# A change to a kernel

A Trainium2 kernel in Tile. Each change is traced through the code before it is run; then its result is given, and at the end why.

## The inputs

From the reference program:

~~~python
D_MODEL = 1024
BATCH = 1
SEQ = 256
DEPTH = 2
GRID_W = 64
CTX_LEN = 256
N_HEADS_NA = 8
HEAD_DIM_NA = 64
D_NA = N_HEADS_NA * HEAD_DIM_NA
WIN_R = 8
WIN_C = 16
Q_BLK_C = 16
HALO_C = Q_BLK_C + WIN_C
N_HEADS_SSD = 8
HEAD_DIM_SSD = 64
D_SSD = N_HEADS_SSD * HEAD_DIM_SSD
N_GROUPS_SSD = 2
D_STATE = 128
D_CONV = 5
CHUNK = 128
DT_MIN = 1e-3
DT_MAX = 1e-1
ROPE_BASE = 10000.0
D_MIX = D_NA + D_SSD
GN = N_GROUPS_SSD * D_STATE
CONV_CH = D_SSD + 2 * GN
OFF_K = D_NA
OFF_V = 2 * D_NA
OFF_Z = 3 * D_NA
OFF_XBC = OFF_Z + D_SSD
OFF_DT = OFF_XBC + CONV_CH
D_IN_PROJ = OFF_DT + 2 * N_HEADS_SSD
D_FF = 2816
N_EXPERTS = 8
TOP_K = 2
D_FF_EXPERT = 3584
N_DENSE = (DEPTH + 1) // 2
N_MOE = DEPTH // 2
DEEPNORM_ALPHA = (2.0 * DEPTH) ** 0.25
DEEPNORM_BETA = (8.0 * DEPTH) ** -0.25
LN_EPS = 1e-5
RMS_EPS = 1e-5
kernel_name = 'hybrid_natten_ssd_moe_deepnorm_dit'
_drawn_inputs = setup_inputs
def setup_inputs(seed: int = 0) -> dict:
    key = jax.random.key(seed)
    ks = jax.random.split(key, 24)
    f32 = jnp.float32
    nrm = lambda k, shape, s: jax.random.normal(k, shape, f32) * s
    dt0 = jnp.exp(jax.random.uniform(ks[11], (DEPTH, 2, N_HEADS_SSD), f32, math.log(DT_MIN), math.log(DT_MAX)))
    return {
        'x': nrm(ks[0], (BATCH, SEQ, D_MODEL), 1.0),
        'c': nrm(ks[1], (BATCH, D_MODEL), 1.0),
        'ctx': nrm(ks[2], (BATCH, CTX_LEN, D_MODEL), 1.0),
        'c_ctx': nrm(ks[3], (D_MODEL,), 1.0),
        'w_mod': nrm(ks[4], (DEPTH, D_MODEL, 6 * D_MODEL), 0.5 * D_MODEL ** -0.5),
        'b_mod': nrm(ks[5], (DEPTH, 6 * D_MODEL), 0.01),
        'w_in': nrm(ks[6], (DEPTH, D_MODEL, D_IN_PROJ), D_MODEL ** -0.5),
        'w_out': nrm(ks[7], (DEPTH, D_MIX, D_MODEL), DEEPNORM_BETA * D_MIX ** -0.5),
        'na_rpb': nrm(ks[8], (DEPTH, N_HEADS_NA, 2 * WIN_R - 1, 2 * WIN_C - 1), 0.1),
        'conv_w': nrm(ks[9], (DEPTH, D_CONV, CONV_CH), D_CONV ** -0.5),
        'conv_b': nrm(ks[10], (DEPTH, CONV_CH), 0.01),
        'dt_bias': dt0 + jnp.log(-jnp.expm1(-dt0)),
        'a_log': jnp.log(jax.random.uniform(ks[12], (DEPTH, 2, N_HEADS_SSD), f32, 1.0, 16.0)),
        'd_skip': 1.0 + nrm(ks[13], (DEPTH, N_HEADS_SSD), 0.01),
        'ssd_norm_w': 1.0 + nrm(ks[14], (DEPTH, D_SSD), 0.01),
        'ln_g': 1.0 + nrm(ks[15], (DEPTH, 2, D_MODEL), 0.01),
        'ln_b': nrm(ks[16], (DEPTH, 2, D_MODEL), 0.01),
        'ffn_w_gate': nrm(ks[17], (N_DENSE, D_MODEL, D_FF), D_MODEL ** -0.5),
        'ffn_w_up': nrm(ks[18], (N_DENSE, D_MODEL, D_FF), D_MODEL ** -0.5),
        'ffn_w_down': nrm(ks[19], (N_DENSE, D_FF, D_MODEL), DEEPNORM_BETA * D_FF ** -0.5),
        'router_w': nrm(ks[20], (N_MOE, D_MODEL, N_EXPERTS), D_MODEL ** -0.5),
        'moe_w_gate': nrm(ks[21], (N_MOE, N_EXPERTS, D_MODEL, D_FF_EXPERT), D_MODEL ** -0.5),
        'moe_w_up': nrm(ks[22], (N_MOE, N_EXPERTS, D_MODEL, D_FF_EXPERT), D_MODEL ** -0.5),
        'moe_w_down': nrm(ks[23], (N_MOE, N_EXPERTS, D_FF_EXPERT, D_MODEL), DEEPNORM_BETA * D_FF_EXPERT ** -0.5),
    }
def setup_inputs(seed=0):
    import zlib
    import numpy as np
    out = dict(_drawn_inputs(seed))
    spreads = {}
    factors = {'b_mod': 3.467, 'na_rpb': 8.0, 'conv_b': 7.844, 'd_skip': 8.0, 'ssd_norm_w': 7.823}
    for name, (base, spread) in spreads.items():
        noise = np.random.default_rng([zlib.crc32(name.encode()), seed]).standard_normal(out[name].shape)
        drawn = base * np.exp(spread * noise) if base else spread * noise
        out[name] = __import__('jax').numpy.asarray(drawn.astype(out[name].dtype))
    for name, factor in factors.items():
        out[name] = (out[name] * factor).astype(out[name].dtype)
    return out
~~~

## The kernel

This version passes the check below. Parts that the changes do not touch are left out, as marked.

~~~python
import itertools
import math
from contextlib import ExitStack
import numpy as np
import concourse.bass as bass
import concourse.tile as tile
from concourse import mybir
F32 = mybir.dt.float32
F32R = mybir.dt.float32r
I32 = mybir.dt.int32
AF = mybir.ActivationFunctionType
OP = mybir.AluOpType
AX = mybir.AxisListType
PSUM = bass.MemoryType.PSUM
DRAM = bass.MemoryType.DRAM
P = 128
D = 1024
NK = D // P
# ... lines 19 to 21 left out
HD = 64
# ... lines 23 to 28 left out
NE = 8
FE = 3584
OFF_K, OFF_V, OFF_Z, OFF_X, OFF_DT = 512, 1024, 1536, 2048, 3072
RW = 94
RHD = 8 * 7
# ... lines 34 to 42 left out
    cols.append(np.concatenate([mask, mask], axis=0))
# ... lines 44 to 55 left out
    cols.append(np.tile(np.arange(256, dtype=np.float32), (P, 1)))
# ... lines 57 to 63 left out
class Build:
# ... lines 65 to 68 left out
        self.uid = 0
        self.filler = []
# ... lines 71 to 74 left out
    def pool(self, es, name, bufs, space=None, side=None):
        kw = dict(name=name, bufs=bufs, reuse_waits="tile")
# ... lines 77 to 83 left out
    def bank(self, nm="acc"):
        self.uid += 1
        tag = self.tags.get(nm, "A")
        return self.ps.tile([P, 512], F32, tag=tag, bufs=self.banks[tag], name=f"{nm}{self.uid}")
    def tbank(self, nm="tr"):
        self.uid += 1
        tag = self.tags.get(nm, "T")
        return self.ps.tile([P, 512], F32, tag=tag, bufs=self.banks[tag], name=f"{nm}{self.uid}")
    def use_banks(self, banks, tags):
        self.esps.close()
        self.banks, self.tags = banks, tags
        self.ps = self.pool(self.esps, "ps", 2, PSUM)
# ... lines 96 to 99 left out
    def split_unit(self, src, shape, nm="u"):
        nc = self.nc
        self.uid += 1
        hi = self.sp.tile(shape, F32R, tag="whi", name=f"{nm}h{self.uid}")
        lo = self.sp.tile(shape, F32R, tag="wlo", name=f"{nm}l{self.uid}")
# ... lines 105 to 112 left out
    def tick(self):
        while self.filler:
            try:
                next(self.filler[0])
                return
            except StopIteration:
                self.filler.pop(0)
    @staticmethod
    def drain(g):
        for _ in g:
            pass
# ... lines 124 to 152 left out
        self.ident = cA[:, C_ID:C_ID + P]
        self.le, self.lt = cA[:, C_LE:C_LE + P], cA[:, C_LT:C_LT + P]
        self.ge, self.gt = cA[:, C_GE:C_GE + P], cA[:, C_GT:C_GT + P]
        self.one = cA[:, C_ONE:C_ONE + P]
# ... lines 157 to 165 left out
        tp = self.tbank()
# ... lines 167 to 171 left out
        tp = self.tbank()
# ... lines 173 to 178 left out
        self.grow = [self.dram.tile([2, 2, D], F32, name=f"grow{l}") for l in range(2)]
# ... lines 180 to 185 left out
            rows = tmp.tile([96, P], F32, name="rows")
# ... lines 187 to 236 left out
        tp = self.tbank()
# ... lines 238 to 253 left out
        ws, keys, units = [], None, None
# ... lines 255 to 264 left out
        sums = lambda q: self.step_sums(ws[q])
# ... lines 266 to 308 left out
        tp = self.tbank()
        nc.tensor.transpose(tp[:16, :P], gc, self.ident)
        gr = pool.tile([16, P], F32, tag="gr", name=f"gr{self.uid}")
# ... lines 312 to 328 left out
    def modulate(self, src, s, j, A, Bc, m, pooled=False):
# ... lines 330 to 341 left out
    def to_mT(self, *args):
        self.drain(self.to_mT_steps(*args))
# ... lines 344 to 357 left out
        W = RHD * RW + 1
        flat = self.rscr[l].rearrange("(c x) -> c x", x=W)
        src = a["na_rpb"][l, :, 4:11, :].rearrange("h r m -> h (r m)").partition_broadcast(64)
# ... lines 361 to 386 left out
    def fm_unit(self, src, m, t0, t1, width=P):
        mhi, mlo = m
        wh, wl = self.split_unit(src, [P, NK, width])
        ps = self.bank("fm")
# ... lines 391 to 396 left out
        def go(o, tt, kp, u):
            tk = slice(tt * P, (tt + 1) * P)
            self.mm3(o, [((mhi[:, 2 * kp + i, tk], mlo[:, 2 * kp + i, tk]),
                          (u[0][:, i, :], u[1][:, i, :])) for i in range(2)],
                     kp == order[0], kp == order[-1])
# ... lines 402 to 409 left out
        ps = [self.bank("tm") for _ in tts]
# ... lines 411 to 431 left out
        tp = self.tbank()
# ... lines 433 to 448 left out
        for kk in (15, 13, 11, 9, 7, 5, 3):
# ... lines 450 to 456 left out
        tp = self.tbank()
# ... lines 458 to 463 left out
        nc.vector.tensor_copy(lv["cs"].rearrange("p r t h -> p (r t h)"), tp[:, :64])
        nc.vector.tensor_tensor(lv["dte"], dtt, lv["dec"][:, 2:4], op=OP.mult)
        tp = self.tbank()
        nc.tensor.transpose(tp[:64, :P], lv["cs"].rearrange("p r t h -> p (r t h)"), self.ident)
        rows = pp.tile([64, P], F32, tag="cth", name=f"csr{l}")
# ... lines 469 to 488 left out
        tt0, nt = 2 * s0, 2 * ns
# ... lines 490 to 508 left out
            rt = pp.tile([P, 256], F32, tag="rt", bufs=1, name=f"rt{l}{ch}")
# ... lines 510 to 519 left out
    def mixer(self, l, m, esm, es_live, mix, fill, before_lat=None, keys=None):
# ... lines 521 to 531 left out
        at = lp.tile([P, 2, 4, 8], F32, name=f"a{l}")
        lv.update(cs=lp.tile([P, 2, 4, 8], F32, name=f"cs{l}"), dec=lp.tile([P, 6, 4, 8], F32, name=f"dec{l}"),
                  dte=lp.tile([P, 2, 4, 8], F32, name=f"dte{l}"))
        cB = lp.tile([P, C_IOTA - C_MASK], F32, name=f"cB{l}")
        cmask = cB[:, 0:64]
        lv.update(cos=cB[:, 64:320], sin=cB[:, 320:576], perm=cB[:, 576:704])
        with ExitStack() as es:
            pp = self.pool(es, f"pp{l}", 2)
            cols = lambda rw, c: rw[:, :, c * P:(c + 1) * P]
            if lat_only:
# ... lines 542 to 550 left out
                affine = before_lat(lp.tile([P, 2, D], F32, tag="xs", name="rows1"))
                for tt, o in self.tm_block(rv, m, [0, 1]):
                    nc.scalar.activation(v[:, tt, :], o, AF.Copy)
                for f in self.filler:
                    self.drain(f)
# ... lines 556 to 565 left out
            lv["xs"] = lp.tile([P, 4, 512], F32, tag="xs", name=f"xs{l}")
# ... lines 567 to 616 left out
    def ssd(self, l, wk, lv, dtt, mix, tts):
        nc = self.nc
        xs, bT, cT, btm = lv["xs"], lv["bT"], lv["cT"], lv["btm"]
        hb = lambda ap: ap[:, :, None].to_broadcast([P, 8, HD])
        dec, dte, cs = lv["dec"], lv["dte"], lv["cs"]
        def chunk_state(tt, r):
            xe = wk.tile([P, 8, HD], F32, tag="xe", name=f"xe{l}{tt}{r}")
            nc.gpsimd.tensor_tensor(xe, xs[:, tt].rearrange("p (h d) -> p h d", h=8),
                                    hb(dte[:, r, tt]), op=OP.mult)
            ps = self.bank("st")
# ... lines 627 to 656 left out
        for tt in tts:
# ... lines 658 to 661 left out
            for g in range(2):
                hs = slice(g * 4, (g + 1) * 4)
# ... lines 664 to 670 left out
                W = wk.tile([P, 4, P], F32, tag="W", bufs=3, name=f"W{l}{tt}{g}")
# ... lines 672 to 715 left out
    def attention(self, l, wk, qT, kT, v, cmask, mix, tts, q0):
# ... lines 717 to 733 left out
        def flip(lat, h, i, p, pT):
            nk = 4 if lat else 2
            tp = self.tbank("pT")
            for kc in range(nk):
                nc.tensor.transpose(tp[:, kc * P:(kc + 1) * P], p[:, kc * P:(kc + 1) * P], self.ident)
            flipped = nc.scalar.activation(pT[:, :nk, i * P:(i + 1) * P],
                                           tp[:, :nk * P].rearrange("p (k q) -> p k q", k=nk), AF.Copy)
            self.flipped = flipped
# ... lines 742 to 761 left out
        for pair in ([0, 1], [2, 3]):
            if pair[0] in tts:
                items += [(pair, h, i) for h in range(8) for i in range(2)]
        sms, ps, pTs = {}, {}, {}
        for n in range(len(items) + 2):
            if n < len(items):
                pair, h, i = items[n]
# ... lines 769 to 775 left out
            if 0 <= n - 1 < len(items):
                pair, h, i = items[n - 1]
# ... lines 778 to 812 left out
    def last_norm(self, xs):
# ... lines 814 to 820 left out
        hs = [slice(half * 512, (half + 1) * 512) for half in range(2)]
# ... lines 822 to 866 left out
    def out_proj(self, l, mx, tts, resid, ot, dst, g, each=False):
        nc, a = self.nc, self.a
        n = len(tts)
        for half in range(2):
            hs = slice(half * 512, (half + 1) * 512)
# ... lines 872 to 890 left out
    def affine(self, x, dst, gb, bb):
        for half in range(2):
            hs = slice(half * 512, (half + 1) * 512)
            self.nc.gpsimd.tensor_tensor(dst[:, hs], x[:, hs], gb[:, hs], op=OP.mult)
            self.nc.gpsimd.tensor_tensor(dst[:, hs], dst[:, hs], bb[:, hs], op=OP.add)
    def ffn(self, m, pf, acc, after_ctx, at_lat, before_last, before_down):
        nc, a = self.nc, self.a
        groups = [(f, min(512, D_FF - f)) for f in range(0, D_FF, 512)]
        def gate_up(rg, ru, c, t0, t1, dst):
            cs = slice(c * P, (c + 1) * P)
            w = t1 - t0
            og = self.fm_unit(rg[:, :, cs], m, t0, t1)
            ou = self.fm_unit(ru[:, :, cs], m, t0, t1)
            self.uid += 1
            sg = pf.tile([P, 512], F32, tag="sg", name=f"sg{self.uid}")
            nc.scalar.activation(sg[:, :w], og, AF.Silu)
            nc.vector.tensor_tensor(sg[:, :w], sg[:, :w], ou, op=OP.mult)
            nc.scalar.activation(dst[0][:, t0:t1], sg[:, :w], AF.Copy)
            nc.vector.tensor_tensor(dst[1][:, t0:t1], sg[:, :w], dst[0][:, t0:t1], op=OP.subtract)
            self.tick()
        def down(rd, nf, hts, tts, first, g=None):
            w = 1024 // nf if nf < 4 else 256
            w = min(w, 512)
            us = []
            if nf < 4:
                us = [self.split_unit(rd[:, :, q * w:(q + 1) * w], [P, nf, w]) for q in range(D // w)]
            order = [(tt, q) for tt in tts for q in range(D // w)] if us else \
                    [(tt, q) for q in range(D // w) for tt in tts]
            u = None
            for n, (tt, q) in enumerate(order):
                hs = slice(q * w, (q + 1) * w)
                if us:
                    u = us[q]
                elif n % len(tts) == 0:
                    u = self.split_unit(rd[:, :, hs], [P, nf, w])
                o = self.bank("fo")[:, :w]
                tk = slice(tt * P, (tt + 1) * P)
                self.mm3(o, [((hh[:, tk], hl[:, tk]), (u[0][:, c, :], u[1][:, c, :]))
                             for c, (hh, hl) in enumerate(hts)], True, True)
                if first:
                    nc.scalar.activation(acc[tt][:, hs], o, AF.Copy)
                elif g is None:
                    nc.vector.tensor_tensor(acc[tt][:, hs], acc[tt][:, hs], o, op=OP.add)
                else:
                    self.uid += 1
                    t = pf.tile([P, 512], F32, tag="sg", name=f"fg{self.uid}")
                    nc.vector.tensor_tensor(t[:, :w], o, g[tt // 2][:, hs], op=OP.mult)
                    nc.vector.tensor_tensor(acc[tt][:, hs], acc[tt][:, hs], t[:, :w], op=OP.add)
        for gi, (f0, n) in enumerate(groups):
# ... lines 940 to 942 left out
            rd = self.raw_tile([P, nf, D], "fd")
            nc.sync.dma_start(rd, a["ffn_w_down"][0, f0:f0 + n, :].rearrange("(k p) f -> p k f", p=P))
            hts = [tuple(pf.tile([P, 512], F32R, tag=f"h{x}", bufs=5, name=f"h{x}{f0}_{c}") for x in "hl")
                   for c in range(nf)]
# ... lines 947 to 980 left out
    def route_weights(self, A, Bc, rwt, pm):
# ... lines 982 to 985 left out
        part = pm.tile([P, 2, NE], F32, name="rpart")
        rs = pm.tile([P, 2, NE], F32, name="rsum")
        pick = pm.tile([P, NE], F32, name="rpick")
# ... lines 989 to 992 left out
        tp = self.tbank()
# ... lines 994 to 997 left out
    def route(self, x, stats, rwt, pm):
        nc = self.nc
        rw, rs, pick, ci = rwt
        self.iota = ci[:, 0:256]
        tri = ci[:, 256:320].rearrange("p (a b) -> p a b", a=NE)
        T = lambda shape, nm, dt=F32: pm.tile(shape, dt, name=nm)
        with ExitStack() as e2:
            pr = self.pool(e2, "rt", 1)
            hT = pr.tile([P, NK, 256], F32, name="hT")
# ... lines 1007 to 1024 left out
            sel, comb = [T([P, 2, NE], n) for n in ("sel", "comb")]
# ... lines 1026 to 1046 left out
            pc = self.bank("cnt")
            for i in range(2):
                nc.tensor.matmul(pc[:, :NE], self.one, sel[:, i], start=(i == 0), stop=(i == 1))
            pos, cnt = T([P, 2, NE], "pos"), T([P, NE], "cnt")
            self.ranked = nc.vector.tensor_copy(pos.rearrange("p i e -> p (i e)"), pp[:, 0:2 * NE])
            yield sel, comb, pos, cnt
            nc.vector.tensor_copy(cnt, pc[:, :NE])
            nc.vector.tensor_reduce(sc[:, 0], lg, AX.X, OP.max)
            nc.vector.tensor_tensor(comb, lg, bc2(sc[:, 0]), op=OP.subtract)
            nc.scalar.activation(comb, comb, AF.Exp)
            nc.vector.tensor_tensor(comb, comb, sel, op=OP.mult)
            nc.vector.tensor_reduce(sc[:, 1], comb, AX.X, OP.add)
            nc.vector.reciprocal(sc[:, 2], sc[:, 1])
            nc.vector.tensor_tensor(comb, comb, bc2(sc[:, 2]), op=OP.mult)
            self.tap("lg", lg)
            self.tap("comb", comb)
            self.tap("pos", pos)
        yield
    def route_turns(self, rt, pm):
        nc = self.nc
        sel, comb, pos, cnt = rt
        num = self.iota[:, 0:NE]
        T = lambda shape, nm, dt=F32: pm.tile(shape, dt, name=nm)
        key, rank, oh = T([P, NE], "key"), T([P, NE], "rank"), T([P, NE, NE], "oh")
        sq = [P, NE, NE]
        nc.vector.scalar_tensor_tensor(key, cnt, 8.0, num, op0=OP.mult, op1=OP.subtract)
        nc.vector.memset(key[:, 0:1], 1e6)
        nc.vector.tensor_tensor(oh, key[:, None, :].to_broadcast(sq), key[:, :, None].to_broadcast(sq), op=OP.is_gt)
        nc.vector.tensor_reduce(rank, oh, AX.X, OP.add)
        nc.vector.tensor_tensor(oh, rank[:, None, :].to_broadcast(sq), num[:, :, None].to_broadcast(sq),
                                op=OP.is_equal)
        sw, turn = T(sq, "sw"), T([P, NE], "turn", I32)
        nc.vector.tensor_tensor(sw, oh, num[:, None, :].to_broadcast(sq), op=OP.mult)
        nc.vector.tensor_reduce(key, sw, AX.X, OP.add)
        nc.vector.tensor_copy(turn, key)
        by_turn = []
        for n, t in enumerate((sel, comb, pos)):
            v = T([P, 2, NE], f"v{n}")
            for i in range(2):
                nc.vector.tensor_tensor(sw, oh, t[:, i, None, :].to_broadcast(sq), op=OP.mult)
# ... lines 1087 to 1095 stand in the diff
        nc.vector.tensor_copy(rest[:, :NE], few)
# ... lines 1097 to 1114 stand in the diff
            self.odd ^= 1
# ... lines 1116 to 1124 stand in the diff
            sfx = "s"
# ... lines 1126 to 1139 stand in the diff
            tp = self.tbank("xe")
# ... lines 1141 to 1148 stand in the diff
                if m:
                    nc.scalar.activation(xe[:, q * 2 + m, :], o, AF.Identity, scale=A, bias=Bc)
                else:
                    nc.vector.tensor_scalar(xe[:, q * 2 + m, :], o, A, Bc, op0=OP.mult, op1=OP.add)
# ... lines 1153 to 1163 stand in the diff
            nc.vector.tensor_copy(ws, tp[:, 256:257])
# ... lines 1165 to 1226 stand in the diff
                if c == 0:
                    nc.scalar.activation(y, o, AF.Copy)
                else:
                    nc.vector.tensor_tensor(y, y, o, op=OP.add)
# ... lines 1231 to 1281 stand in the diff
            J[0] = J0
        else:
            first = (0, todo[0]) if todo else ("side", side)
# ... lines 1285 to 1339 stand in the diff
    def run(self):
        es0 = ExitStack()
        with es0:
            self.setup(es0)
            self.body()
            self.esraw.close()
            self.esps.close()
    def body(self):
        nc, a, tc = self.nc, self.a, self.tc
        stop = self.stop
# ... lines 1350 to 1352 left out
        mp = self.pool(esm, "m0", 1, side="right")
        m = (mp.tile([P, NK, 512], F32R, name="mhi0"), mp.tile([P, NK, 512], F32R, name="mlo0"))
        with ExitStack() as e1:
            xp = self.pool(e1, "x0", 1)
            xT = xp.tile([P, NK, 512], F32, name="xT")
            for tt in tts:
                t = xp.tile([P, D], F32, name=f"x0{tt}")
                src = a["ctx"] if tt < 2 else a["x"]
                nc.sync.dma_start(t, src[0, (tt % 2) * P:(tt % 2 + 1) * P, :])
                for j4 in range(2):
                    tp = self.tbank()
                    for jj in range(4):
                        j = j4 * 4 + jj
                        nc.tensor.transpose(tp[:, jj * P:(jj + 1) * P], t[:, j * P:(j + 1) * P], self.ident)
# ... lines 1367 to 1372 left out
        with ExitStack() as eX:
            mixp = self.pool(eX, "mix0", 1)
            mix = {tt: mixp.tile([P, D], F32, name=f"mix0{tt}") for tt in tts}
# ... lines 1376 to 1397 left out
        res.update({tt: rc.tile([P, D], F32, name=f"res{tt}") for tt in (0, 1)})
        A, Bc = self.affine_cols(0, 1, 0, 0)
        with ExitStack() as eO:
            po = self.pool(eO, "po0", 1)
            ot = lambda tt, nm: po.tile([P, 512], F32, tag="ot", bufs=2, name=nm)
            for tt in tts:
                src = a["ctx"] if tt < 2 else a["x"]
# ... lines 1405 to 1416 left out
        acc.update({tt: pa.tile([P, D], F32, name=f"acc{tt}") for tt in (0, 1)})
        g2 = {}
# ... lines 1419 to 1422 left out
        def before_last():
            g2.update({s: self.bcast(pa, self.grow[0][1, s, :], f"g{s}", f"g20{s}") for s in range(2)})
            for tt in tts:
                nc.gpsimd.tensor_tensor(acc[tt], acc[tt], g2[tt // 2], op=OP.mult)
                nc.gpsimd.tensor_tensor(acc[tt], acc[tt], res[tt], op=OP.add)
            return g2
        def after_ctx():
            self.drain(self.close_layer(acc, [0, 1]))
        def before_down():
            cols1.append(self.affine_cols(1, 0, 0, 1))
# ... lines 1433 to 1435 left out
        self.filler = [self.close_layer(acc, [2, 3])]
        for tt in tts:
            self.tap(f"xf0{tt}", acc[tt])
        eF.close()
        eC.close()
        if stop == "ffn0":
            esm.close()
            eA.close()
            eR.close()
            return
        def before_lat(two):
            for f in self.filler:
                self.drain(f)
            self.filler = [self.to_mT_steps([acc[2], acc[3]], 1, A, Bc, m)]
            def rows(gain, bias):
                for i, src in enumerate((gain, bias)):
                    nc.scalar.dma_start(two[:, i, :], src.partition_broadcast(P))
                return two[:, 0, :], two[:, 1, :]
            return lambda: self.ln_affine(0, 1, [2, 3], acc, resl, rows)
        eE = ExitStack()
        pe = self.pool(eE, "pe", 1)
        rwt = self.route_load(pe)
        tts = [2, 3]
        mix = {tt: accl.tile([P, D], F32, tag=f"al{tt}", name=f"mix1{tt}") for tt in tts}
        with ExitStack() as eM:
# ... lines 1461 to 1470 stand in the diff
            esm.close()
            eE.close()
            eA.close()
            eR.close()
            return
        esx = ExitStack()
        mx = self.mix_T(1, mix, tts, self.pool(esx, "mx1", 1, side="right"))
        with eE:
            self.mraw = [self.pool(eE, "mrawa", 7)]
            self.first_raw = self.raw2.tile([P, 2, 2048], F32, tag="raw", name="mraw2")
            self.odd = 1
            eX = ExitStack()
            px = self.pool(eX, "px", 1)
            ot = lambda tt, nm: accl.tile([P, 512], F32, tag=f"al{tt}", name=nm)
            g1 = self.bcast(px, self.grow[1][0, 1, :], "g1", "g11")
            gen = self.out_proj(1, mx, tts, resl, ot, resl, {1: g1}, True)
            sts = {tt: self.small.tile([P, 2, 6], F32, tag="bst", bufs=4, name=f"bst1{tt}") for tt in tts}
            for n, tt in enumerate(gen):
# ... lines 1489 to 1496 left out
            for tt in tts:
                mean, rstd = self.moments_of(sts[tt])
                nb = self.small.tile([P, 1], F32, tag="nb", bufs=4, name=f"nb1{tt}")
                stats.append((mean, nb, rstd))
# ... lines 1501 to 1503 left out
            stats = [(nb, rstd) for _, nb, rstd in stats]
            esx.close()
            self.esraw.close()
            al = [resl[2], resl[3]]
            hl = self.pool(eE, "hl", 1, side="right")
            xn = [hl.tile([P, D], F32, name=f"xn{i}") for i in range(2)]
            routing = self.route(al, stats, rwt, pe)
            with eM:
                next(routing)
                for t, x, (nb, rstd) in zip(xn, al, stats):
                    nc.scalar.activation(t, x, AF.Identity, scale=rstd, bias=nb)
                rt = next(routing)
                gate = self.ranked
            self.drain(routing)
            for t, n in zip(al, ("ln_g", "ln_b")):
                nc.sync.dma_start(t, a[n][1, 0].partition_broadcast(P))
            def close_norm():
                for half in range(2):
                    hs = slice(half * 512, (half + 1) * 512)
                    t = self.modp.tile([P, 512], F32, tag="bm", name=f"res{half}")
                    gb, bb = al[0][:, hs], al[1][:, hs]
                    for out, x, y, op in ((t, xn[1][:, hs], gb, OP.mult), (gb, xn[0][:, hs], gb, OP.mult),
# ... lines 1526 to 1528 left out
                        for _ in range(3):
                            yield
            eX.close()
            if stop == "route":
                eE.close()
                eA.close()
                eR.close()
                return
            with ExitStack() as eJ:
                pj = self.pool(eJ, "pj", 1)
                self.mraw += [self.pool(eJ, "mrawb", NB), None, [(accl, f"al{tt}") for tt in tts],
                              [(self.sp, "whi"), (self.sp, "wlo")]]
                self.raw_turn = [2, 2, 0, 0, 0, 0, 0, 0, 0, 3, 4, 4, 4, 4] + [1] * NB
# ... lines 1542 to 1562 stand in the diff
_INS = ["x", "c", "ctx", "c_ctx", "w_mod", "b_mod", "w_in", "w_out", "na_rpb", "conv_w", "conv_b", "dt_bias",
        "a_log", "d_skip", "ssd_norm_w", "ln_g", "ln_b", "ffn_w_gate", "ffn_w_up", "ffn_w_down", "router_w",
        "moe_w_gate", "moe_w_up", "moe_w_down"]
def kernel(**inputs):
    import concourse.bacc as bacc
    from concourse.bass_utils import run_bass_kernel_spmd
    nc = bacc.Bacc("TRN2", target_bir_lowering=False, num_devices=1)
    arrays, aps = {}, {}
    for name in _INS + ["consts", "zeros"]:
# ... lines 1572 to 1578 left out
        aps[name] = nc.dram_tensor(f"in_{name}_dram", arr.shape, mybir.dt.from_np(arr.dtype),
                                   kind="ExternalInput").ap()
    aps["out"] = nc.dram_tensor("out_0_dram", (1, 256, D), F32, kind="ExternalOutput").ap()
# ... lines 1582 to 1585 left out
~~~

## The check

Each version is built for the chip and then run in the instruction-level simulator with its race detector on. The run must end, and the outputs must be finite and agree with the reference within bounds. A version can fail by a data race, a semaphore race, a deadlock, NaN or inf, wrong values, a read of memory that it has not written, or a refusal by the build. The simulator fills memory that was never written with NaN and refuses most reads of bytes that still belong to an earlier tile. Tile gives a tile its slot at its first write; tiles of one tag take their slots in the order in which the code first writes them, while other ready work may be reordered; a deadlock over slots is found when the kernel is built.

## Change 1, to the kernel above

~~~diff
--- before.py
+++ after.py
@@ -1087,9 +1087,10 @@
                 nc.vector.tensor_reduce(v[:, i], sw, AX.X, OP.add)
             by_turn.append(v)
         cap, few = T([P, NE], "cap"), T([P, NE], "few")
-        nc.vector.tensor_scalar(cap, rank, 1.0, 128.0, op0=OP.is_equal, op1=OP.mult)
-        nc.vector.tensor_scalar(few, rank, 2.0, 64.0, op0=OP.is_equal, op1=OP.mult)
-        nc.vector.scalar_tensor_tensor(cap, cap, 64.0, few, op0=OP.add, op1=OP.add)
+        nc.vector.tensor_scalar(cap, rank, 32.0, 64.0, op0=OP.mult, op1=OP.min)
+        for n, more in ((0, 32.0), (1, 160.0), (2, 32.0), (7, -32.0)):
+            nc.vector.tensor_scalar(few, rank, float(n), more, op0=OP.is_equal, op1=OP.mult)
+            nc.vector.tensor_tensor(cap, cap, few, op=OP.add)
         rest, mx = T([P, NE + 1], "rest", I32), T([P, 1], "kmx")
         nc.vector.tensor_tensor(few, cnt, cap, op=OP.subtract)
         nc.vector.tensor_reduce(mx, few, AX.X, OP.max)
@@ -1097,18 +1098,20 @@
         nc.vector.tensor_copy(rest[:, NE:], mx)
         later = T([P, 2, NE], "later")
         nc.vector.tensor_tensor(later, pos, cap[:, None, :].to_broadcast([P, 2, NE]), op=OP.subtract)
-        return by_turn, turn, rest, (sel, comb, later)
-    def moe_raw(self, src, nm):
+        last = T([P, 2, 1], "last")
+        nc.vector.tensor_scalar(last, later[:, :, 0:1], -192.0, None, op0=OP.add)
+        return by_turn, turn, rest, (sel, comb, later), (sel, comb, last)
+    def moe_raw(self, src, nm, paired=False):
         self.uid += 1
         n, f = src.shape[0] // P, src.shape[1]
         self.raw_turn.append(self.raw_turn.pop(0))
         pool = self.mraw[self.raw_turn[-1]]
+        rows = src.rearrange("(p k) f -> p k f" if paired else "(k p) f -> p k f", p=P)
         if isinstance(pool, list):
             halves = []
             for i, (p, tag) in enumerate(pool):
                 t = p.tile([P, D], F32, tag=tag, name=f"{nm}{self.uid}{i}").rearrange("p (k f) -> p k f", f=f)
-                rows = src.shape[0] // 2
-                self.nc.sync.dma_start(t, src[i * rows:(i + 1) * rows].rearrange("(k p) f -> p k f", p=P))
+                self.nc.sync.dma_start(t, rows[:, i * n // 2:(i + 1) * n // 2, :])
                 halves.append(t)
             return halves
         if pool is None:
@@ -1116,9 +1119,9 @@
             t = self.first_raw[:, self.odd, :].rearrange("p (k f) -> p k f", f=f)
         else:
             t = pool.tile([P, n, f], F32, tag="mraw", name=f"{nm}{self.uid}")
-        self.nc.sync.dma_start(t, src.rearrange("(k p) f -> p k f", p=P))
+        self.nc.sync.dma_start(t, rows)
         return [t[:, :n // 2, :], t[:, n // 2:, :]]
-    def slots(self, J, M, e, col, n, rt, nm, side=False):
+    def slots(self, J, M, e, col, W, rt, nm, side=False):
         nc, pj = self.nc, M["pj"]
         sel, comb, pos = rt[:3]
         if side:
@@ -1126,14 +1129,17 @@
         else:
             sfx = M["turn"] % 2
             M["turn"] += 1
-        W = 64 * n
-        J.update(e=e, nm=nm, pT=[], ws=[], n=n, side=side, sfx=sfx)
-        io = self.iota[:, 0:W].rearrange("p (n s) -> p n s", n=n)
-        pick = [pj.tile([P, n, 2, 64], F32, tag=f"pick{i}", bufs=1, name=f"pick{nm}{i}") for i in range(2)]
+        tiles = [64] * (W // 64) + [32] * (W % 64 // 32)
+        n = len(tiles)
+        J.update(e=e, nm=nm, pT=[], ws=[], tiles=tiles, side=side, sfx=sfx)
+        pick = [pj.tile([P, n, P], F32, tag=f"pick{i}", bufs=1, name=f"pick{nm}{i}") for i in range(2)]
         for i in range(2):
-            for a in range(2):
-                nc.vector.tensor_scalar(pick[i][:, :, a, :], io, pos[:, i, col:col + 1], sel[:, i, col:col + 1],
-                                        op0=OP.is_equal, op1=OP.mult)
+            for q, w in enumerate(tiles):
+                for a in range(P // w):
+                    nc.vector.tensor_scalar(pick[i][:, q, a * w:(a + 1) * w], self.iota[:, q * 64:q * 64 + w],
+                                            pos[:, i, col:col + 1], sel[:, i, col:col + 1],
+                                            op0=OP.is_equal, op1=OP.mult)
+        W = tiles[0] if n == 1 else 64 * n
         xe = pj.tile([P, NK, W], F32, tag=f"xe{sfx}", bufs=1, name=f"xe{nm}")
         J["xe"] = xe
         for q in range(4):
@@ -1141,8 +1147,8 @@
             for m in range(2):
                 j = q * 2 + m
                 for i in range(2):
-                    nc.tensor.matmul(tp[:, m * W:(m + 1) * W], M["xn"][i][:, j * P:(j + 1) * P], pick[i][:, :, 0, :],
-                                     start=(i == 0), stop=(i == 1))
+                    nc.tensor.matmul(tp[:, m * W:(m + 1) * W], M["xn"][i][:, j * P:(j + 1) * P],
+                                     pick[i][:, :, 0:W // n], start=(i == 0), stop=(i == 1))
             for m in range(2):
                 A, Bc = [v[:, 1, q * 2 + m:q * 2 + m + 1] for v in M["cols"]]
                 o = tp[:, m * W:(m + 1) * W]
@@ -1153,11 +1159,10 @@
             yield
         for q in range(n):
             tp = self.tbank("pt")
-            both = [pick[i][:, q].rearrange("p a s -> p (a s)") for i in range(2)]
             for i in range(2):
-                nc.tensor.transpose(tp[:, i * P:(i + 1) * P], both[i], self.ident)
+                nc.tensor.transpose(tp[:, i * P:(i + 1) * P], pick[i][:, q], self.ident)
             for i in range(2):
-                nc.tensor.matmul(tp[:, 256:257], both[i], comb[:, i, col:col + 1], start=(i == 0), stop=(i == 1))
+                nc.tensor.matmul(tp[:, 256:257], pick[i][:, q], comb[:, i, col:col + 1], start=(i == 0), stop=(i == 1))
             pT = pj.tile([P, 256], F32R, tag=f"pT{sfx}{q}", bufs=1, name=f"pT{nm}{q}")
             nc.scalar.activation(pT, tp[:, :256], AF.Copy)
             ws = pj.tile([P, 1], F32, tag=f"ws{sfx}{q}", bufs=1, name=f"ws{nm}{q}")
@@ -1165,62 +1170,95 @@
             J["pT"].append(pT)
             J["ws"].append(ws)
             yield
-    def pair(self, o, x, w0, w1, first, last):
-        for g, w in enumerate((w0, w1)):
-            self.last_mm = self.nc.tensor.matmul(o[64 * g:64 * g + 64, :], x, w, start=first, stop=last)
+        J["ready"] = True
+    def beside(self, o, x, ws, first, last):
+        n = P // len(ws)
+        for g, w in enumerate(ws):
+            self.last_mm = self.nc.tensor.matmul(o[n * g:n * g + n, :w.shape[1]], x, w, start=first, stop=last)
     def jobs(self, M, todo, J0=None, side=None, finish=None):
         nc, a, pj = self.nc, self.a, M["pj"]
         g2, acc = M["g2"], M["acc"]
-        nch = FE // 512
+        main = [(0, 1024), (1024, 1024), (2048, 1024), (3072, 512)]
+        thin = [(f, 512) for f in range(0, FE, 512)]
         def weights(w, e, r0, r1, c0, c1):
             if isinstance(e, int):
                 return w[e, r0:r1, c0:c1]
             return w[bass.ds(e, 1), r0:r1, c0:c1].rearrange("o r c -> (o r) c")
-        def xs(J, k, q):
-            return J["xe"][:, k, q * 64:(q + 1) * 64]
-        def gate_up(J, c, os, kq):
-            gr, ur = [self.moe_raw(weights(a[w][0], J["e"], kq * 512, (kq + 1) * 512, c * 512, (c + 1) * 512), "mg")
-                      for w in ("moe_w_gate", "moe_w_up")]
-            for kk in range(2):
-                for i in range(2):
-                    k = kq * 4 + kk * 2 + i
-                    for q, o in enumerate(os):
-                        self.pair(o, xs(J, k, q), gr[kk][:, i, :], ur[kk][:, i, :], k == 0, k == NK - 1)
+        def banks(J, w):
+            return [[self.bank("gu") for _ in range(w // 512 if s == 64 else 1)] for s in J["tiles"]]
+        def gate_up(J, blk, os, part):
+            c0, w = blk
+            kn = 2048 // w
+            for r in range(part * NK // kn // 2, (part + 1) * NK // kn // 2):
+                gr, ur = [self.moe_raw(weights(a[n][0], J["e"], r * kn * P, (r + 1) * kn * P, c0, c0 + w), "mg")
+                          for n in ("moe_w_gate", "moe_w_up")]
+                for kk in range(kn):
+                    k = r * kn + kk
+                    g, u = [x[kk // (kn // 2)][:, kk % (kn // 2), :] for x in (gr, ur)]
+                    for q, s in enumerate(J["tiles"]):
+                        x = J["xe"][:, k, q * 64:q * 64 + s]
+                        if s == 64:
+                            for b, o in enumerate(os[q]):
+                                cs = slice(b * 512, (b + 1) * 512)
+                                self.beside(o, x, [g[:, cs], u[:, cs]], k == 0, k == NK - 1)
+                        else:
+                            hs = [slice(b * w // 2, (b + 1) * w // 2) for b in range(2)]
+                            self.beside(os[q][0], x, [m[:, h] for m in (g, u) for h in hs], k == 0, k == NK - 1)
                     self.tick()
-        def act(J, c, os):
+        def act(J, blk, os):
             hs = []
-            for q, o in enumerate(os):
-                h = pj.tile([P, 512], F32, tag="h", bufs=3, name=f"h{J['nm']}{c}{q}")[:64]
-                nc.scalar.activation(h, o[:64], AF.Silu)
-                nc.vector.tensor_tensor(h, h, o[64:], op=OP.mult)
-                hs.append(h)
+            for s, two in zip(J["tiles"], os):
+                w = 512 if s == 64 else blk[1] // 2
+                for o in two:
+                    self.uid += 1
+                    h = pj.tile([P, 512], F32, tag="h", bufs=3, name=f"h{J['nm']}{self.uid}")[:64, :w]
+                    nc.scalar.activation(h, o[:64, :w], AF.Silu)
+                    nc.vector.tensor_tensor(h, h, o[64:, :w], op=OP.mult)
+                    hs.append(h)
             return hs
-        def flip(J, c, hs):
-            out = []
-            for q, h in enumerate(hs):
-                tp = self.tbank("hT")
-                for jj in range(4):
-                    self.last_flip = nc.tensor.transpose(tp[:, jj * 64:(jj + 1) * 64], h[:, jj * P:(jj + 1) * P],
-                                                         self.ident[:64, :64])
-                hT = pj.tile([P, 4, 64], F32, tag="hh", bufs=4, name=f"hh{J['nm']}{c}{q}")
-                nc.scalar.activation(hT, tp[:, :256].rearrange("p (j s) -> p j s", j=4), AF.Copy)
-                out.append(hT)
+        def flip(J, blk, hs):
+            out, hs = [], iter(hs)
+            for s in J["tiles"]:
+                hT = []
+                for _ in range(blk[1] // 512 if s == 64 else 1):
+                    h = next(hs)
+                    n = h.shape[1] // P
+                    tp = self.tbank("hT")
+                    for jj in range(n):
+                        c0 = jj // 2 * 256 + jj % 2
+                        self.last_flip = nc.tensor.transpose(tp[:, jj * 64:(jj + 1) * 64], h[:, c0:c0 + 255:2],
+                                                             self.ident[:64, :64])
+                    self.uid += 1
+                    t = pj.tile([P, 4, 64], F32, tag="hh", bufs=4, name=f"hh{J['nm']}{self.uid}")
+                    nc.scalar.activation(t[:, :n], tp[:, :n * 64].rearrange("p (j s) -> p j s", j=n), AF.Copy)
+                    hT.append(t)
+                if s == 64:
+                    out.append(lambda t, odd, hT=hT: hT[t // 2][:, t % 2 * 2 + odd, :])
+                else:
+                    m = n // 2
+                    out.append(lambda t, odd, hT=hT, m=m: hT[0][:, t % m * 2 + odd, t // m * 32:t // m * 32 + 32])
             return out
-        def down(J, c, hT):
-            src = a["moe_w_down"][0]
+        def rows(J, blk, t):
+            return self.moe_raw(weights(a["moe_w_down"][0], J["e"], blk[0] + t * 256, blk[0] + (t + 1) * 256, 0, D),
+                                "md", True)
+        def parts(s, rd):
+            w = D * s // P
+            return [rd[:, 0, c:c + w] for c in range(0, D, w)]
+        def down(J, c, blk, hT):
+            last = c == len(main) - 1
             if J["side"]:
                 os = [self.bank("ys") for _ in hT]
             elif c == 0:
                 os = J["y"] = [self.bank("y") for _ in hT]
             else:
                 os = J["y"]
-            for kq in range(2):
-                rd = self.moe_raw(weights(src, J["e"], c * 512 + kq * 256, c * 512 + (kq + 1) * 256, 0, D), "md")
-                for kk in range(2):
-                    jj = kq * 2 + kk
-                    for o, x in zip(os, hT):
-                        self.pair(o, x[:, jj, :], rd[kk][:, 0, :512], rd[kk][:, 0, 512:],
-                                  jj == 0 and (J["side"] or c == 0), jj == 3 and (J["side"] or c == nch - 1))
+            nt = blk[1] // 256
+            for t in range(nt):
+                rd = rows(J, blk, t)
+                for odd in range(2):
+                    for s, o, x in zip(J["tiles"], os, hT):
+                        self.beside(o, x(t, odd), parts(s, rd[odd]), t + odd == 0 and (J["side"] or c == 0),
+                                    t == nt - 1 and odd == 1 and (J["side"] or last))
             if not J["side"]:
                 return
             for y, o in zip(J["ys"], os):
@@ -1231,51 +1269,66 @@
         def evac(J):
             if J["side"]:
                 for y, ws in zip(J["ys"], J["ws"]):
-                    nc.vector.scalar_tensor_tensor(y, y, ws, g2, op0=OP.mult, op1=OP.mult)
+                    nc.vector.scalar_tensor_tensor(y, y, ws, g2[2], op0=OP.mult, op1=OP.mult)
                 return
-            J["ys"] = [pj.tile([P, 512], F32, tag=f"ys{q}", bufs=1, name=f"ys{J['nm']}{q}") for q in range(J["n"])]
-            for y, o, ws in zip(J["ys"], J["y"], J["ws"]):
-                nc.vector.scalar_tensor_tensor(y, o, ws, g2, op0=OP.mult, op1=OP.mult)
+            J["ys"] = []
+            for q, (s, o, ws) in enumerate(zip(J["tiles"], J["y"], J["ws"])):
+                n = P // s
+                y = pj.tile([P, 512], F32, tag=f"ys{q}", bufs=1, name=f"ys{J['nm']}{q}")[:, :D // n]
+                nc.vector.scalar_tensor_tensor(y, o[:, :D // n], ws, g2[n], op0=OP.mult, op1=OP.mult)
+                J["ys"].append(y)
         def split(y, nm):
-            hi = pj.tile([P, 512], F32R, tag="yh", bufs=2, name=f"yh{nm}")
-            lo = pj.tile([P, 512], F32R, tag="yl", bufs=2, name=f"yl{nm}")
+            w = y.shape[1]
+            hi = pj.tile([P, 512], F32R, tag="yh", bufs=2, name=f"yh{nm}")[:, :w]
+            lo = pj.tile([P, 512], F32R, tag="yl", bufs=2, name=f"yl{nm}")[:, :w]
             nc.scalar.activation(hi, y, AF.Copy)
             nc.vector.tensor_tensor(lo, y, hi, op=OP.subtract)
             return hi, lo
-        def back(os, pT, i, parts, start, stop):
-            for n, x in enumerate(parts):
-                for half, o in enumerate(os):
-                    ps = slice(half * 64, half * 64 + 64)
-                    nc.tensor.matmul(o, pT[ps, i * P:(i + 1) * P], x[ps, :], start=start and n == 0,
-                                     stop=stop and n == 1)
+        def back(os, s, pT, i, parts, start, stop):
+            w = D * s // P
+            for g in range(P // s):
+                ps = slice(g * s, (g + 1) * s)
+                c = g * w % 512
+                for n, x in enumerate(parts):
+                    nc.tensor.matmul(os[g * w // 512][:, c:c + w], pT[ps, i * P:(i + 1) * P], x[ps, :],
+                                     start=start and n == 0, stop=stop and n == 1)
         def scatter(J):
-            for q, (y, pT) in enumerate(zip(J["ys"], J["pT"])):
-                parts = split(y, f"{J['nm']}{q}")
+            for q, (s, y, pT) in enumerate(zip(J["tiles"], J["ys"], J["pT"])):
+                hl = split(y, f"{J['nm']}{q}")
                 for i in range(2):
                     os = [self.tbank("sc") for _ in range(2)]
-                    back(os, pT, i, parts, True, True)
+                    back(os, s, pT, i, hl, True, True)
                     for half, o in enumerate(os):
                         hs = slice(half * 512, (half + 1) * 512)
                         nc.vector.tensor_tensor(acc[i][:, hs], acc[i][:, hs], o, op=OP.add)
         def scatter_last(J, os):
-            parts = split(J["ys"][0], "last")
+            hl = split(J["ys"][0], "last")
             for i in range(2):
-                back(os[i], J["pT"][0], i, parts, False, True)
+                back(os[i], J["tiles"][0], J["pT"][0], i, hl, False, True)
             finish(os)
             with self.tc.issue_after(self.after_norm.ins):
                 for i in range(2):
                     for half in range(2):
                         nc.scalar.activation(acc[i][:, half * 512:(half + 1) * 512], os[i][half], AF.Copy)
-        steps, few = [], 0
+        def fill(key, *gen):
+            def go():
+                for g in gen:
+                    yield from g
+                J[key]["ready"] = True
+            J.setdefault(key, {})
+            self.filler.append(go())
+        def need(key):
+            while key in J and "ready" not in J[key]:
+                self.tick()
+        after = [(0, 1), (0, 2), (1, 1), (2, 1), (3, 1), (4, 1), (6, 0)]
+        steps = []
         for n in range(len(todo)):
-            for c in range(nch):
+            for c in range(len(main)):
                 steps.append((n, c))
-                if side is not None and n > 1:
-                    if few % 5 == 1:
-                        steps.append(("side", few // 5))
-                    few += 1
+                if (n, c) in after and side is not None:
+                    steps.append(("side", after.index((n, c))))
         if not todo:
-            steps = [("side", c) for c in range(nch)]
+            steps = [("side", c) for c in range(len(thin))]
         self.uid += 1
         J = {n: {} for n in [*range(len(todo)), "side"]}
         if J0 is not None:
@@ -1285,55 +1338,58 @@
             self.drain(self.slots(J[first[0]], M, *first[1], f"t0_{self.uid}_", not todo))
         prev, late = None, None
         for n, c in steps + [(None, None)]:
-            if n == "side" and c == 0:
-                J[n]["ys"] = [pj.tile([P, 512], F32, tag=f"yss{q}", bufs=1, name=f"yss{self.uid}{q}")
-                              for q in range(J[n]["n"])]
             if n is not None:
-                os = [self.bank("gu") for _ in range(J[n]["n"])]
-                gate_up(J[n], c, os, 0)
+                need(n)
+                blk = (thin if n == "side" else main)[c]
+                if n == "side" and c == 0:
+                    J[n]["ys"] = [pj.tile([P, 512], F32, tag=f"yss{q}", bufs=1, name=f"yss{self.uid}{q}")
+                                  for q in range(len(J[n]["tiles"]))]
+                if todo and (n, c) == (0, 1):
+                    fill("side", self.slots(J["side"], M, *side, f"s{self.uid}_", True))
+                if n == 0 and c == 2:
+                    fill("close", M["close"]())
+                if n != "side" and c == 2 and n + 1 < len(todo):
+                    fill(n + 1, self.slots(J[n + 1], M, *todo[n + 1], f"t{n + 1}_{self.uid}_"))
+                os = banks(J[n], blk[1])
+                gate_up(J[n], blk, os, 0)
             if prev is not None:
-                pn, pc, h = prev
-                hT = flip(J[pn], pc, h)
+                pn, pc, pb, h = prev
+                hT = flip(J[pn], pb, h)
             if n is not None:
-                gate_up(J[n], c, os, 1)
+                gate_up(J[n], blk, os, 1)
                 if finish and (n, c) == steps[-1]:
                     break
-                h = act(J[n], c, os)
+                h = act(J[n], blk, os)
             if late is not None:
+                need("close")
                 scatter(J[late])
                 late = None
             if prev is not None:
-                down(J[pn], pc, hT)
-                if pc == nch - 1:
+                down(J[pn], pc, pb, hT)
+                if pc == len(thin if pn == "side" else main) - 1:
                     evac(J[pn])
                     late = pn
             if n is not None:
-                if c == 2 and n == 0:
-                    self.filler.append(M["close"]())
-                if c == 3 and n != "side" and n + 1 < len(todo):
-                    self.filler.append(self.slots(J[n + 1], M, *todo[n + 1], f"t{n + 1}_{self.uid}_"))
-                if c == 3 and n == 1 and side is not None:
-                    self.filler.append(self.slots(J["side"], M, *side, f"s{self.uid}_", True))
-                prev = (n, c, h)
+                prev = (n, c, blk, h)
         if not finish:
             scatter(J[late])
             return
-        down(J[pn], pc, hT)
-        J, e = J[n], J[n]["e"]
+        down(J[pn], pc, pb, hT)
+        J = J[n]
         fin = [[self.bank("fin") for _ in range(2)] for _ in range(2)]
         def add_acc(i, after):
             with self.tc.issue_after(after.ins):
                 for half in range(2):
                     self.last_mm = nc.tensor.matmul(fin[i][half], self.ident, acc[i][:, half * 512:(half + 1) * 512],
                                                     start=True, stop=False)
-        rows = lambda kq: weights(a["moe_w_down"][0], e, c * 512 + kq * 256, c * 512 + (kq + 1) * 256, 0, D)
-        rds = [self.moe_raw(rows(kq), "md") for kq in range(2)]
-        h = act(J, c, os)
-        hT = flip(J, c, h)[0]
+        rds = [rows(J, blk, t) for t in range(blk[1] // 256)]
+        h = act(J, blk, os)
+        hT = flip(J, blk, h)[0]
+        s = J["tiles"][0]
         add_acc(0, self.last_flip)
-        for jj in range(4):
-            rd = rds[jj // 2][jj % 2]
-            self.pair(J["y"][0], hT[:, jj, :], rd[:, 0, :512], rd[:, 0, 512:], False, jj == 3)
+        for t, rd in enumerate(rds):
+            for odd in range(2):
+                self.beside(J["y"][0], hT(t, odd), parts(s, rd[odd]), False, t == len(rds) - 1 and odd == 1)
         add_acc(1, self.last_mm)
         evac(J)
         scatter_last(J, fin)
@@ -1461,10 +1517,12 @@
             self.mixer(1, m, esm, eM, mix, [self.mod_group(1, 1, modp), self.mod_group(1, 2, modp)], before_lat)
         cols2 = self.affine_cols(1, 1, 1, 0)
         rwt = self.route_weights(*cols2, rwt, pe)
-        g2 = pe.tile([P, 512], F32, name="g2")
-        for half in range(2):
-            nc.sync.dma_start(g2[half * 64:(half + 1) * 64],
-                              self.grow[1][1, 1, half * 512:(half + 1) * 512].partition_broadcast(64))
+        g2 = {}
+        for n in (2, 4):
+            g2[n] = pe.tile([P, D // n], F32, name=f"g2{n}")
+            for i in range(n):
+                nc.sync.dma_start(g2[n][i * P // n:(i + 1) * P // n],
+                                  self.grow[1][1, 1, i * D // n:(i + 1) * D // n].partition_broadcast(P // n))
         for tt in tts:
             self.tap(f"mix1{tt}", mix[tt])
         if stop in ("proj1", "mix1"):
@@ -1542,21 +1600,24 @@
                 M = dict(pj=pj, xn=xn, cols=cols2, g2=g2, acc=al, turn=0, close=close_norm)
                 J0 = {}
                 with tc.high_priority():
-                    self.drain(self.slots(J0, M, 0, 0, 1, rt, "t0_"))
-                bt, turns, rest, later = self.route_turns(rt, pe)
+                    self.drain(self.slots(J0, M, 0, 0, 32, rt, "t0_"))
+                bt, turns, rest, later, last = self.route_turns(rt, pe)
                 sp = (mybir.EngineType.SP,)
                 turn = [0] + [nc.values_load(turns[0:1, p:p + 1], engines=sp, min_val=0, max_val=NE - 1)
-                              for p in [2, 5, 6, 3, 4, 7, 1]]
+                              for p in [3, 4, 5, 6, 2, 7, 1]]
                 with tc.issue_after(gate.ins), tc.issue_after(powed.ins):
-                    ranks = [0, 2, 5, 6, 3, 4, 7]
-                    self.jobs(M, [(turn[t], p, 2 if p == 2 else 1, bt) for t, p in enumerate(ranks)], J0,
-                              (turn[7], 1, 3, bt), self.last_norm)
+                    ranks = [0, 3, 4, 5, 6, 2, 7]
+                    self.jobs(M, [(turn[t], p, {0: 32, 2: 96, 7: 32}.get(p, 64), bt) for t, p in enumerate(ranks)], J0,
+                              (turn[7], 1, 192, bt), self.last_norm)
                 n = nc.values_load(rest[0:1, NE:], min_val=-P, max_val=256)
                 with tc.If(n > 0):
                     for e in range(NE):
                         n = nc.values_load(rest[0:1, e:e + 1], min_val=-192, max_val=256)
                         with tc.If(n > 0):
-                            self.jobs(M, [], None, (e, e, 3, later))
+                            self.jobs(M, [], None, (e, e, 192, later))
+                        if e == 0:
+                            with tc.If(n > 192):
+                                self.jobs(M, [], None, (0, 0, 64, last))
                     self.last_norm([[t[:, :512], t[:, 512:]] for t in al])
         eA.close()
         eR.close()
~~~

### Trace

1. Hunks in order.
- `route_turns`: new `cap` formula; adds `last` = `later[:, :, 0:1]` − 192.
- `moe_raw`: `paired` row layout `(p k) f`; halves sliced on `k`.
- `slots`: takes width `W`; tiles of 64 or 32; `pick` is `[P, n, P]`; sets `J["ready"]`.
- `pair` becomes `beside`: 2 or 4 column groups of one PSUM bank.
- `jobs`: blocks of 1024/512 columns; tags `h` (bufs 3), `hh` (bufs 4), `ys{q}`; bank names `gu`, `y`, `ys`, `sc`.
- `back`: `P // s` partition groups into the two `sc` banks.
- Loop: `fill`/`need`, new `after` list.
- `g2` becomes `{2: [P,512], 4: [P,256]}`.
- Call site: widths 32/64/96/192, extra `If(n > 192)`.

2. Does `cap` match the job widths? `min(32·rank, 64)` gives 0, 32, 64, 64, ... for ranks 0, 1, 2, 3, .... After the additions: rank 0 = 32, rank 1 = 192, rank 2 = 96, ranks 3–6 = 64, rank 7 = 32. The call site uses `{0: 32, 2: 96, 7: 32}.get(p, 64)` and 192 for the side job. These agree. Expert 0 has rank 0 through `memset(key[:, 0:1], 1e6)`. Its overflow is up to 224 slots: 192 by the `later` job and the rest by `last` (pos − 224, width 64). `rest` ranges from −192 to 224, inside `min_val=-192, max_val=256`.

3. `slots` with W=32: `tiles=[32]`, four copies of `iota[:, 0:32]` fill 128 columns; `W=32`, the gather reads `pick[:, :, 0:32]`. With W=96: `tiles=[64,32]`, then `W=128`. The gather reads `pick[:, 1, 0:64]`, which is two copies of slots 64–95, all written. `gate_up` reads only `xe[:, k, 64:96]`. With W=192: 2·192 = 384 columns fit a 512-column bank. After the transpose, `pT` rows repeat the slots per group of `w` partitions, and so does `ws`.

4. `gate_up`, block (0,1024): `kn=2`, `r` runs 0..1 for part 0 and 2..3 for part 1, so `k` = 0..7. Each raw tile is `[P,2,1024]` with halves `[P,1,1024]`; index `kk // 1`, `kk % 1`. Block (3072,512): `kn=4`, `r` = 0 then 1, index `kk // 2`, `kk % 2`. For s=32, `beside` writes gate-lo, gate-hi, up-lo, up-hi at partitions 0, 32, 64, 96. Each is its own quadrant, so each `start` at `k == 0` clears only its own bits. `act` multiplies `o[:64]` by `o[64:]`, pairing gate-lo with up-lo. Consistent.

5. `flip` and paired rows. `c0` = 0, 1, 256, 257; `h[:, c0:c0+255:2]` has 128 columns, and the last slice ends at 512, in bounds. Partition p of transpose `jj` holds feature `256·(jj//2) + 2p + odd`. Paired `rows` give `rd[odd]` row `2p + odd` of each 256-row block, both for `t[:, :1]`/`t[:, 1:]` and for the list-pool halves. For s=32, w=512: `n=4`, `m=2`; t=2 reads index `0+odd`, columns 32:64, which is the hi half, features 512+2p+odd. For w=256: `n=2`, `m=1`, and only `t[:, :2]` is written and read. The late-bound `t` is shadowed by the lambda argument and `m` is bound by default. Matches.

6. Slots. The rank-2 job makes 2+1 = 3 `h` tiles against bufs 3 and 3 `hh` tiles against bufs 4; the previous step's tiles are released by `flip` and `down`, which come earlier in the code. It needs 3 `gu` banks, the same count as the side job. The `use_banks` call for this phase is left out, so the bank total cannot be formed.

7. `down`/`evac` for s=32: `parts` gives four 256-column pieces, one per quadrant, accumulated over `c` with `start` only at `c == 0, t + odd == 0`. `evac` reads `o[:, :256]` with `g2[4]`, written by four DMAs of 32 partitions before use. Layout agrees with `i * D // n`.

8. `back` for s=64, for comparison: `w=512`, g=0 goes to `os[0]` from `pT[0:64]`, g=1 to `os[1]` from `pT[64:128]`. Each row tile has its own bank.

9. `back` for s=32: `w = 1024·32/128 = 256`.
- g=0: `ps=0:32`, bank `os[0]`, columns 0:256.
- g=1: `ps=32:64`, `g*w//512 = 0`, bank `os[0]`, columns 256:512.
- g=2: `ps=64:96`, `os[1]`, columns 0:256.
- g=3: `ps=96:128`, `os[1]`, columns 256:512.

Both operands `pT[ps, ...]` and `x[ps, :]` start at partition 32g, so each g is a different row tile. Each output covers 128 partitions, all four quadrants. Are g=0 and g=1 kept apart? The lo matmul of g=0 is followed directly on TensorE by the hi matmul of g=1, into the same tile `os[0]`. Their columns are disjoint, so no data dependency exists, and both read `hi`/`lo` already waited for by g=0. Tile gives two TensorE instructions queue order only. The Trainium skill, "PSUM — Partial Sum Buffer", states that different row tiles may not access one bank at the same time, that software must synchronize them, and that such writes raised the collision error. The Trainium skill, "TensorE: Matmul & The Clock Gate", states that matmuls in distinct row groups run concurrently, starting a few ns apart; in-order start and end does not prevent overlap. No printed line puts a wait between g=0 and g=1, or g=2 and g=3. This is a PSUM bank conflict.

10. When is it reached? J0 has `tiles=[32]`. At step (1,0) `down` finishes c=3, `evac` runs and `late=0`. At step (1,1) `scatter(J[0])` calls `back(os, 32, ...)`. This is outside any `If`, so it runs on every input. It recurs for the rank-2 job's second tile and in `scatter_last` (rank 7).

11. Written-bits in the same code. In `scatter`, g=0 completes hi (start) and lo before g=1's `start` clears the bank's bits; the data of g=0 stays and is only read afterwards. Values hold. In `scatter_last`, `add_acc` sets bits over all 512 columns and `back` uses `start=False`, so it accumulates. The `stop` on g=0 precedes g=1's writes to other columns; the flag has no effect on the chip.

12. Loop order. `fill("side")` at (0,1), and `need("side")` ticks until ready before the side step. `J[0]` is J0, marked ready by `slots`. `after` has seven entries, c=0..6, with the last after (6,0); its scatter happens at (6,2), before the break at (6,3). `need("close")` precedes every scatter when `todo` is set; with empty `todo` the key is absent and the loop exits. `pick` tags with bufs 1 are consumed in filler order. The removed filler appends carried no waits.

13. Weighing. Indices, capacities and the accumulation flags of `scatter` close in steps 2–7 and 11. The bank count in step 6 is not visible and a slot deadlock there is only possible. The row-tile pair in step 9 is present on every schedule and every input, first at J0's scatter. The forecast is a PSUM bank conflict, reported as a race; a refusal at build time for the same pair is the lesser alternative.

Verdict before the run: it fails with a data race (chance of passing: 17 in 100).

### Result

The version failed with a data race.

~~~text
PsumBankConflict: PSUM bank conflict (core 0): PE WRITE(sc946_9462) and the earlier PE WRITE(sc946_9462) both use PSUM bank 0, partitions 0-31, and nothing orders them: the earlier instruction is PE instruction #5370 and engine PE is only synchronized with PE instructions through #5367. PSUM collision: two Tensor Engine matmuls from different row tiles (stationary operands at SBUF partitions 0 and 32, tiling mode 32x128) write the same PSUM bank quadrant (partitions 0-127 and 0-127) without ordering. The PE array runs different row tiles of one tiling mode concurrently; on trn2 this is NRT error 1004 (PSUM_COLLISION) at 4 or more fp32 columns per matmul and silently wrong sums at 1-2 columns.
Prior Instruction I-9465 :  PE Matmult wait:S[DVE_49]>=1053 out=[dt.float32@sc946_9462_set:[[512, 128], [1, 256]]] in=[dt.float32r@ylt0_0_9459_set:[[512, 32], [1, 256]], dt.float32r@pTt0_0_8435_set:[[256, 32], [1, 128]]] start_tensor_calc=False stop_tensor_calc=True tile_size=(32, 128) tile_position=(0, 0) 
Current Instruction I-9466 :  PE Matmult out=[dt.float32@sc946_9462_set+256:[[512, 128], [1, 256]]] in=[dt.float32r@yht0_0_9458_set+16384:[[512, 32], [1, 256]], dt.float32r@pTt0_0_8435_set+8192:[[256, 32], [1, 128]]] start_tensor_calc=True stop_tensor_calc=False tile_size=(32, 128) tile_position=(32, 0) 
~~~

## Trying a fix

Step 9 found this fault. sc946_9462 is os[0] in J0's scatter; I-9465 is g=0's lo matmul, I-9466 g=1's hi, at columns 256 onward. `scatter_last` repeats it. One row tile per bank in `back` avoids the pair; block-placed `y` gives that without extra banks.

~~~diff
--- before.py
+++ after.py
@@ -1275,6 +1275,14 @@
             for q, (s, o, ws) in enumerate(zip(J["tiles"], J["y"], J["ws"])):
                 n = P // s
-                y = pj.tile([P, 512], F32, tag=f"ys{q}", bufs=1, name=f"ys{J['nm']}{q}")[:, :D // n]
-                nc.vector.scalar_tensor_tensor(y, o[:, :D // n], ws, g2[n], op0=OP.mult, op1=OP.mult)
+                w = D // n
+                y = pj.tile([P, 512], F32, tag=f"ys{q}", bufs=1, name=f"ys{J['nm']}{q}")
+                if s == 64:
+                    nc.vector.scalar_tensor_tensor(y, o, ws, g2[n], op0=OP.mult, op1=OP.mult)
+                else:
+                    nc.vector.memset(y, 0.0)
+                    for g in range(n):
+                        ps, c = slice(g * s, (g + 1) * s), g * w % 512
+                        nc.vector.scalar_tensor_tensor(y[ps, c:c + w], o[ps, :w], ws[ps, :], g2[n][ps, :],
+                                                       op0=OP.mult, op1=OP.mult)
                 J["ys"].append(y)
         def split(y, nm):
@@ -1285,18 +1293,16 @@
             nc.vector.tensor_tensor(lo, y, hi, op=OP.subtract)
             return hi, lo
-        def back(os, s, pT, i, parts, start, stop):
-            w = D * s // P
-            for g in range(P // s):
-                ps = slice(g * s, (g + 1) * s)
-                c = g * w % 512
+        def back(os, pT, i, parts, start, stop):
+            for half, o in enumerate(os):
+                ps = slice(half * 64, half * 64 + 64)
                 for n, x in enumerate(parts):
-                    nc.tensor.matmul(os[g * w // 512][:, c:c + w], pT[ps, i * P:(i + 1) * P], x[ps, :],
+                    nc.tensor.matmul(o, pT[ps, i * P:(i + 1) * P], x[ps, :],
                                      start=start and n == 0, stop=stop and n == 1)
         def scatter(J):
-            for q, (s, y, pT) in enumerate(zip(J["tiles"], J["ys"], J["pT"])):
+            for q, (y, pT) in enumerate(zip(J["ys"], J["pT"])):
                 hl = split(y, f"{J['nm']}{q}")
                 for i in range(2):
                     os = [self.tbank("sc") for _ in range(2)]
-                    back(os, s, pT, i, hl, True, True)
+                    back(os, pT, i, hl, True, True)
                     for half, o in enumerate(os):
                         hs = slice(half * 512, (half + 1) * 512)
@@ -1305,5 +1311,5 @@
             hl = split(J["ys"][0], "last")
             for i in range(2):
-                back(os[i], J["tiles"][0], J["pT"][0], i, hl, False, True)
+                back(os[i], J["pT"][0], i, hl, False, True)
             finish(os)
             with self.tc.issue_after(self.after_norm.ins):
~~~

Each bank now takes one 64-row tile. For s=32, the two 32-row groups meet in that contraction, and the zeros from `memset` cancel the wrong group's columns. Operands of each `evac` piece share a start partition. No tile or bank is added, and the build already passed slot allocation. What weighs against it is a value or ordering fault after the first scatter, which the stopped run could not show. Chance of passing: 81 in 100.

The patched version passed the check.

The run confirms that block-placed `y` with one 64-row tile per half passes, so the patch cures the fault; it was not run on a chip. It keeps 32-slot jobs and their four column groups, but `back` contracts 64 rows again and `split` takes a half-zero 512-column `y`. "Each bank now takes one 64-row tile" is false for `fin`, which also takes `add_acc`'s 128-row `self.ident` matmuls.

## Why change 1 failed

The rule is in the message and in the Trainium skill, "PSUM — Partial Sum Buffer": different row tiles of one tiling mode must not write one bank quadrant without synchronization, and disjoint columns do not help. Before the change each `half` wrote its own bank `o`, so no two row tiles met in one bank within a call of `back`. A chip would be harmed too: both sources give error 1004 at 4 or more columns (not run on a chip).

The trace in hindsight. Steps 9 and 10 decided it, and `t0_0` confirms J0.

Step 11 is false in "g=0 completes hi (start) and lo before g=1's `start`": nothing orders the two. Step 3's "reads only `xe[:, k, 64:96]`" holds for the 32-slot tile alone; the 64-slot tile reads 0:64.

Step 6 rested on the left-out `use_banks` call. The build of the failing version succeeded, and the patched version adds no tile, which settles the slot doubt there and the build refusal raised in step 13. The failing run stopped before the recurrences in step 10 (rank 2, `scatter_last`).

To carry over. When a change makes matmuls contract over slices of fewer than 128 partitions, list the start partition, the PSUM bank and the quadrants written by each. Different row tiles of one tiling mode that write the same quadrant need different banks, or a wait or an explicit drain between them, even when their columns are disjoint.
